# A change to a kernel

A Trainium2 kernel in Tile for eight cores. Each change is traced through the code before it is run; then its result is given, and at the end why.

## The inputs

From the reference program:

~~~python
D_MODEL = 1024
BATCH = 1
SEQ = 256
DEPTH = 1
GRID_W = 64
CTX_LEN = 256
HEAD_DIM = 64
RWKV_WIDTH = D_MODEL
RWKV_HEADS = RWKV_WIDTH // HEAD_DIM
DECAY_LORA = 64
ICLR_LORA = 64
GATE_LORA = 128
GN_EPS = 64e-5
NORM_EPS = 1e-12
CONV_WIDTH = D_MODEL
CONV_GROUPS = CONV_WIDTH // HEAD_DIM
CONV_K = 3
N_EXPERTS = 32
TOP_K = 4
D_FF = D_MODEL
SWIGLU_LIMIT = 7.0
SWIGLU_ALPHA = 1.702
MOE_BLOCK = 256
RMS_EPS = 1e-6
K_OFF = 0
V_OFF = K_OFF + RWKV_WIDTH
DECAY_OFF = V_OFF + RWKV_WIDTH
ICLR_OFF = DECAY_OFF + 2 * DECAY_LORA
STATE_COLS = ICLR_OFF + 2 * ICLR_LORA
R_OFF = STATE_COLS
GLORA_OFF = R_OFF + RWKV_WIDTH
SHIFT_COLS = GLORA_OFF + GATE_LORA
CONV_OFF = SHIFT_COLS
GATE_OFF = CONV_OFF + 3 * CONV_WIDTH
N_IN = GATE_OFF + 2 * D_MODEL
kernel_name = 'hybrid_rwkv7_shortconv_moe_diffusion_block'
~~~

The reference program's inputs, by name, type and shape, before any split over the cores:

~~~text
x: bfloat16 [1, 256, 1024]
c: bfloat16 [1, 1024]
ctx: bfloat16 [1, 256, 1024]
c_ctx: bfloat16 [1024]
w_ada: bfloat16 [1, 1024, 6144]
b_ada: bfloat16 [1, 6144]
norm_pre_mix: bfloat16 [1, 1024]
norm_post_mix: bfloat16 [1, 1024]
norm_pre_ffn: bfloat16 [1, 1024]
norm_post_ffn: bfloat16 [1, 1024]
w_in: bfloat16 [1, 1024, 8576]
mu_shift: bfloat16 [1, 3456]
w0: bfloat16 [1, 2, 1024]
w_decay_up: bfloat16 [1, 2, 64, 1024]
a0: bfloat16 [1, 2, 1024]
w_iclr_up: bfloat16 [1, 2, 64, 1024]
k_k: bfloat16 [1, 1024]
k_a: bfloat16 [1, 1024]
r_k: bfloat16 [1, 16, 64]
w_gate_up: bfloat16 [1, 128, 1024]
ln_x_w: bfloat16 [1, 1024]
ln_x_b: bfloat16 [1, 1024]
conv_w: bfloat16 [1, 3, 1024]
w_out: bfloat16 [1, 1024, 1024]
w_router: bfloat16 [1, 1024, 32]
b_router: bfloat16 [1, 32]
w_exp_in: bfloat16 [1, 32, 1024, 2048]
b_exp_in: bfloat16 [1, 32, 2048]
w_exp_out: bfloat16 [1, 32, 1024, 1024]
b_exp_out: bfloat16 [1, 32, 1024]
~~~

## The kernel

This version passes the check below. Parts that the changes do not touch are left out, as marked.

~~~python
import contextlib
import math
import numpy as np
import concourse.bass as bass
import concourse.tile as tile
from concourse import mybir
BF = mybir.dt.bfloat16
F16 = mybir.dt.float16
F32 = mybir.dt.float32
OP = mybir.AluOpType
AF = mybir.ActivationFunctionType
GROUPS = [list(range(8))]
CEXP = 0.5 * math.exp(-0.5)
LN16 = math.log(16.0)
LN32 = math.log(32.0)
NSLOT = 128
NPRE = 10
NPRE2 = 8
def input_shard_spec():
    a = ("core_a", "core_b", "hbm")
    return {
        "w_ada": (None, None, a), "b_ada": (None, a),
        "w_decay_up": (None, None, None, a), "w_iclr_up": (None, None, None, a),
        "w0": (None, None, a), "a0": (None, None, a),
        "k_k": (None, a), "k_a": (None, a), "r_k": (None, a, None),
        "w_gate_up": (None, None, a), "ln_x_w": (None, a), "ln_x_b": (None, a),
        "conv_w": (None, None, a), "w_out": (None, a, None),
        "w_exp_in": (None, a, None, None), "b_exp_in": (None, a, None),
        "w_exp_out": (None, a, None, None), "b_exp_out": (None, a, None),
    }
# ... lines 31 to 47 left out
def _sel_table():
    t = np.zeros((128, 8), np.float32)
    p = np.arange(128)
    for j in range(4):
        t[:, j] = p % 4 == j
    t[:, 4] = p % 2 == 0
    t[:, 5] = p % 2 == 1
    t[:, 6] = p < 64
    t[:, 7] = p >= 64
    return t
def kernel(tc, ins, outs):
    nc = tc.nc
    V, S, G, T, SY = nc.vector, nc.scalar, nc.gpsimd, nc.tensor, nc.sync
# ... lines 61 to 65 left out
    def cost(eng, o, fast=False):
        if not hasattr(o, "shape"):
            o = o.ap
        n = 1
        for v in o.shape[1:]:
            n *= v
        load[eng] += 0.04 + n * 0.00086 if eng == "S" else 0.06 + n * (0.0006 if fast else 0.00105)
    def tt(eng, o, a, b, op):
        if eng is V:
            cost("V", o, True)
        return eng.tensor_tensor(out=o, in0=a, in1=b, op=op)
    def ts(eng, o, a, s1, op0, s2=None, op1=None):
        if eng is V:
            cost("V", o, True)
        if op1 is None:
            return eng.tensor_scalar(out=o, in0=a, scalar1=s1, scalar2=None, op0=op0)
        return eng.tensor_scalar(out=o, in0=a, scalar1=s1, scalar2=s2, op0=op0, op1=op1)
    def stt(o, a, s, b, op0, op1):
        cost("V", o)
        return V.scalar_tensor_tensor(out=o, in0=a, scalar=s, in1=b, op0=op0, op1=op1)
    def act(o, i, f, **k):
        cost("S", o)
        return S.activation(o, i, f, **k)
    def mm(o, l, r, start=True, stop=True, **k):
        return T.matmul(o, l, r, start=start, stop=stop, **k)
    def evac(o, i, scale=None, eng=None):
        n = 1
        for v in o.shape[1:]:
            n *= v
        if eng == "S" or eng is None and load["S"] + n * 0.00086 <= load["V"] + n * 0.00105:
            cost("S", o)
            return S.activation(o, i, AF.Copy) if scale is None else act(o, i, AF.Copy, scale=scale)
        cost("V", o)
        return V.tensor_copy(o, i) if scale is None else V.tensor_scalar(out=o, in0=i, scalar1=scale, scalar2=None, op0=OP.mult)
    def after(a, b):
        tc.add_manual_dep(a.ins, b.ins.name, mybir.DependencyInfo(mybir.DependencyClass.NoSync, mybir.DependencyReason.DATA), reason="issue order")
    def rebalance():
        load["V"] = load["S"] = 0.0
    w1 = ins["w_exp_in"][0]
    w2 = ins["w_exp_out"][0]
    with tc.tile_pool(name="glob", bufs=1) as gp, tc.tile_pool(name="wexp", bufs=NPRE) as wp, contextlib.ExitStack() as octx:
        cst = gp.tile([128, 20, 128], F16, name="cst")
        ident = cst[:, C_ID, :]
        x2T = gp.tile([128, 8, 32], F32, name="x2T")
        g2n = gp.tile([128, 8], F32, name="g2n")
        h2all = gp.tile([128, 2, 1024], F16, name="h2all")
        gall = gp.tile([128, 2, 4], F32, name="gall")
        wchunks = {}
        def wsrc(e, part):
            if part < 4:
                fo = 1024 * (part % 2) + 512 * (part // 2)
                return w1[e, :, fo:fo + 512] if isinstance(e, int) else w1[e, :, fo:fo + 512].rearrange("o k f -> (o k) f")
            fo = 512 * (part - 4)
            return w2[e, :, fo:fo + 512] if isinstance(e, int) else w2[e, :, fo:fo + 512].rearrange("o k f -> (o k) f")
        def load_chunk(e, part, wp_=None, behind=None):
            t = (wp_ or wp).tile([128, 8, 512], BF, name="wc", tag="wc")
            if behind is not None:
                V.tensor_copy(t[:, 0, 0:1], behind)
            SY.dma_start(t[:], wsrc(e, part).rearrange("(k p) f -> p k f", p=128))
            wchunks[e, part] = t
        with contextlib.ExitStack() as mctx:
            mp = mctx.enter_context(tc.tile_pool(name="mix", bufs=1))
            pp = mctx.enter_context(tc.tile_pool(name="psm", bufs=8, space=bass.MemoryType.PSUM))
            mgc = tc.tile_pool(name="mixg", bufs=1, side="right")
            mgp = mgc.__enter__()
            mwc = tc.tile_pool(name="mixw", bufs=1)
            mw_ = mwc.__enter__()
            mac = tc.tile_pool(name="mixa", bufs=1)
            ma = mac.__enter__()
            def bank(dt=F32):
                return pp.tile([128, 512 if dt == F32 else 1024], dt, name="bk", tag="bk")
            prm = mp.tile([128, 128], BF, name="prm")
            rows = {}
            nrow = [0]
            def prow(key, ap, n, eng):
                rows[key] = nrow[0]
                eng.dma_start(prm[nrow[0]:nrow[0] + n, :], ap)
                nrow[0] += n
# ... lines 144 to 147 left out
            wada = ma.tile([128, 8, 768], BF, name="wada", tag="big")
            xt = ma.tile([128, 4, 1024], BF, name="xt")
            xo = mp.tile([32, 1024], BF, name="xo")
            sel = mp.tile([128, 8], F32, name="sel")
            def load_ada(q):
                SY.dma_start(wada[:, 4 * q:4 * q + 4, :],
                             ins["w_ada"][0, 512 * q:512 * q + 512, :].rearrange("(k p) f -> p k f", p=128))
# ... lines 155 to 160 left out
            CC = nrow[0]
# ... lines 162 to 175 left out
            CA = nrow[0]
            wz = {}
            wv = ins["w_in"][0].rearrange("(k p) f -> p k f", p=128)
            wdu = ma.tile([128, 128], BF, name="wdu")
            wiu = ma.tile([128, 128], BF, name="wiu")
            wgu = ma.tile([128, 128], BF, name="wgu")
            def load_z(nm):
                _, off, sh = [b for b in blocks if b[0] == nm][0]
                w = 256 if nm == "lwa" else 128
                t = wz[nm] if nm in wz else (mgp if nm in ("gc", "xin", "ga", "gbr", "gb") else ma).tile([128, 8, w], BF, name="wz_" + nm)
                SY.dma_start(t[:], wv[:, :, bass.ds(off + pid * 128, 128)] if sh else wv[:, :, off:off + w])
                wz[nm] = t
            load_z("k")
            idb = mp.tile([128, 128], BF, name="idb")
            V.tensor_copy(idb[:], ident)
            pc = mp.tile([128, 128], F32, name="pc")
            def col(key, k=0, n=1):
                return pc[:, rows[key] + k:rows[key] + k + n]
            def pcols(a, b):
                pt = bank(BF)
                T.transpose(pt[:, :b], prm[:b, :], idb[:b, :b])
                V.tensor_copy(pc[:, a:b], pt[:, a:b])
            pcols(0, CC)
            sil = ma.tile([128, 8, 2], F16, name="sil")
            tnh = ma.tile([128, 16], F32, name="tnh")
# ... lines 201 to 207 left out
            modm = ma.tile([128, 6, 2], F32, name="modm")
            ts(V, modm[:], psm[:, :12].rearrange("p (i s) -> p i s", s=2), 0.5, OP.mult)
            tt(V, modm[:], modm[:], col("bada", 0, 6).unsqueeze(2).to_broadcast([128, 6, 2]), OP.add)
            moda = gp.tile([128, 8, 12], F32, name="moda")
# ... lines 212 to 215 left out
            gate_t = ma.tile([128, 8, 256], BF, name="wz_lwa")
# ... lines 217 to 234 left out
            NR = nrow[0]
            for c in range(2):
                SY.dma_start(xo[16 * c:16 * c + 16, :], ins["x"][0, bass.ds(pid * 16 + 128 * c, 16), :])
            wo = mp.tile([128, 1024], BF, name="wo")
            SY.dma_start(wo[:], ins["w_out"][0])
            wr = mp.tile([128, 8, 32], BF, name="wr")
            G.dma_start(wr[:], ins["w_router"][0].rearrange("(k p) e -> p k e", p=128))
            br = mp.tile([1, 32], BF, name="br")
# ... lines 243 to 246 left out
            gs = mp.tile([128, 8, 2], F32, name="gs")
            for s_ in range(2):
                gs_inst = stt(gs[:, :, s_], mall[:, 8:16, s_], 1.0, col("npm", 0, 8), OP.add, OP.mult)
            nhalf = mp.tile([128, 8], F32, name="nhalf")
            V.memset(nhalf[:], -0.5)
            ss = mp.tile([128, 4], F32, name="ss")
            junk = ma.tile([128, 1024], F16, name="junk")
            rst = mp.tile([128, 4], F32, name="rst")
            dg = ma.tile([128, 4, 128], F16, name="dg")
            bx = ma.tile([128, 2, 6], F32, name="bx")
            ba = ma.tile([128, 2], F32, name="ba")
# ... lines 258 to 272 left out
            hTx = mgp.tile([128, 8, 256], F16, name="hTx")
            hTc = ma.tile([128, 8, 256], F16, name="hTc")
# ... lines 275 to 280 left out
            def zblock(nm, n, w0=0):
                ps = bank()
                sk = dict(skip_group_check=True)
                for k in range(8):
                    if n == 512:
                        mm(ps[:, :256], wz[nm][:, k, w0:w0 + 128], hTc[:, k, :], k == 0, False, **sk)
                    mm(ps[:, n - 256:n], wz[nm][:, k, w0:w0 + 128], hTx[:, k, :], k == 0 and n == 256, k == 7, **sk)
                return ps
            Dm = {}
            def shift_mats(nm, eng):
                n = 256 if nm in ("r", "lg") else 512
                D = ma.tile([128, 7, 128], F16, name="D_" + nm)
                msc = ma.tile([128, 7], F32, name="msc_" + nm)
# ... lines 294 to 305 left out
            def zraw(nm, n, w0=0, key=None):
                ps = zblock(nm, n, w0)
                z16 = ma.tile([128, 512], F16, name="z16", tag="z16", bufs=3)
                evac(z16[:, :n], ps[:, :n])
                return z16, n, key or nm
            def shift(zz):
                z16, n, nm = zz
                D = Dm[nm]
# ... lines 314 to 327 left out
            hw0 = mp.tile([128, 4], F32, name="hw0")
            ts(V, hw0[:, 0:2], col("w0", 0, 2), 0.5, OP.mult)
            ts(V, hw0[:, 2:4], col("a0", 0, 2), 0.5, OP.mult)
            cka = mp.tile([128, 1], F32, name="cka")
            ts(V, cka[:], col("k_a"), -1.0, OP.mult, 2.0, OP.add)
            bls = mp.tile([128, 2], F32, name="bls")
            V.memset(bls[:, 0:1], -LN16)
            V.memset(bls[:, 1:2], -LN32)
            b16 = mp.tile([128, 1], F32, name="b16")
            V.memset(b16[:], LN16)
            smask = ma.tile([128, 512], F32, name="smask")
# ... lines 339 to 341 left out
            for d in range(2):
                dl = ma.tile([128, 16], F32, name=f"dl{d}")
# ... lines 344 to 346 left out
            k16 = mw_.tile([128, 512], F16, name="k16")
            v16 = mw_.tile([128, 512], F16, name="v16")
            r16 = mw_.tile([128, 256], F16, name="r16")
            la16 = ma.tile([128, 512], F16, name="la16")
            tl16 = ma.tile([128, 512], F16, name="tl16")
            sg16 = ma.tile([128, 256], F16, name="sg16")
            sel2 = sel[:, 6:8]
            scr = ma.tile([128, 6, 512], F32, name="scr", tag="big")
            ep = mp.tile([128, 2, 16], F32, name="ep")
            At, Bt, Kt, Rt, kd2, ex, tas = [], [], [], [], [], [], []
            dcs = {}
            def decay_a(d):
# ... lines 359 to 363 left out
                C = scr[:, 2 + d, :]
# ... lines 365 to 367 left out
                mc = ma.tile([128, 16], F32, name=f"mc{d}")
                lc = ma.tile([128, 16], F32, name=f"lc{d}")
# ... lines 370 to 383 left out
            def decay_b(d):
                C, Dx = dcs[d]
                eA = ma.tile([128, 512], F16, name=f"eA{d}")
                eB = ma.tile([128, 512], F16, name=f"eB{d}")
                eR = ma.tile([128, 256], F16, name=f"eR{d}")
# ... lines 389 to 398 left out
            def iclr(d):
                pa = bank()
                mm(pa[:], wiu[64 * d:64 * d + 64, :], la16[64 * d:64 * d + 64, :])
                ta = ma.tile([128, 512], F16, name=f"ta{d}")
                act(ta[:], pa[:], AF.Tanh, scale=0.5, bias=hw0[:, 2 + d:3 + d])
                kd = mw_.tile([128, 512], F16, name=f"kd{d}")
                act(kd[:], ta[:], AF.Identity, scale=col("k_a"), bias=cka[:])
                tt(V, kd[:], kd[:], k16[:], OP.mult)
                tas.append(ta)
                kd2.append(kd)
            raw = {}
            for nm in ("gc", "xin", "gb", "ga", "gbr"):
                raw[nm] = mw_.tile([128, 256], F16, name="raw_" + nm)
            def gate_block(nm):
                psl = zblock(nm, 256)
                if nm in ("ga", "gbr"):
                    act(raw[nm][:], psl[:, :256], AF.Tanh, scale=0.5)
                else:
                    evac(raw[nm][:], psl[:, :256], eng="S")
            zlw = zraw("lwa", 512, 0, "lw")
            zk = zraw("k", 512)
# ... lines 420 to 425 left out
            ksq = ma.tile([128, 512], F32, name="ksq")
            act(ksq[:], psk[:], AF.Square, scale=col("k_k"))
            evac(k16[:], psk[:], eng="S")
            kq = ma.tile([128, 512], F16, name="kq")
            ts(G, kq[:], k16[:], col("k_k"), OP.mult)
            psl = shift(zla)
            evac(la16[:], psl[:], eng="S")
            pss = bank()
            for i in range(4):
                mm(pss[:, 2 * i:2 * i + 2], ksq[:, 128 * i:128 * i + 128], sel2)
            kn = mw_.tile([128, 8], F32, name="kn")
# ... lines 437 to 445 left out
            psv = shift(zv)
            evac(v16[:], psv[:], eng="S")
            kne = ma.tile([128, 8, 64], F16, name="kne")
            V.tensor_copy(kne[:], kn[:].unsqueeze(2).to_broadcast([128, 8, 64]))
            psn = bank()
            for i in range(4):
                mm(psn[:, 128 * i:128 * i + 128], kne[:, 2 * i:2 * i + 2, :].rearrange("p h c -> p (h c)"), ident)
            kk16 = mw_.tile([128, 512], F16, name="kk16")
            tt(V, kk16[:], psn[:], kq[:], OP.mult)
            psr = shift(zr)
            evac(r16[:], psr[:, :256], eng="S")
            for d in range(2):
                eA, eB, eR = ex[d]
                at = mw_.tile([128, 512], F16, name=f"at{d}")
                bt = mw_.tile([128, 512], F16, name=f"bt{d}")
                kt = mw_.tile([128, 512], F16, name=f"kt{d}")
                rt = mw_.tile([128, 256], F16, name=f"rt{d}")
                tt(V, at[:], kk16[:], eA[:], OP.mult)
                stt(bt[:], tas[d][:], 1.0, kk16[:], OP.add, OP.mult)
                tt(V, bt[:], bt[:], eB[:], OP.mult)
                tt(V, kt[:], kd2[d][:], eB[:], OP.mult)
# ... lines 467 to 470 left out
            psl = shift(zlg)
            act(sg16[:], psl[:, :256], AF.Tanh, scale=0.5)
            ts(G, sg16[:], sg16[:], 0.5, OP.mult, 0.5, OP.add)
            pcols(CA, NR)
            g1n = mp.tile([128, 8], F32, name="g1n")
            tt(V, g1n[:], mall[:, 16:24, 0], col("npo", 0, 8), OP.mult)
            gs2 = mp.tile([128, 8], F32, name="gs2")
            stt(gs2[:], mall[:, 32:40, 0], 1.0, col("npf", 0, 8), OP.add, OP.mult)
            tt(V, g2n[:], mall[:, 40:48, 0], col("nqf", 0, 8), OP.mult)
            sh2 = mall[:, 24:32, 0]
            psg = bank()
            mm(psg[:, :256], wgu[:], sg16[:])
            gg = mw_.tile([128, 256], F16, name="gg")
            evac(gg[:], psg[:, :256], eng="S")
            epsc = gp.tile([128, 2], F32, name="epsc")
            G.memset(epsc[:, 0:1], 1e-6)
            G.memset(epsc[:, 1:2], 64e-5 / 256)
            dum = gp.tile([128, 2], F32, name="dum")
# ... lines 489 to 496 left out
            cv = mw_.tile([128, 256], F16, name="cv")
            bvl = raw["ga"]
            rb = raw["xin"]
            rkc = mp.tile([128, 1], F32, name="rkc")
            def branch_a():
                u16 = raw["gc"]
                tt(V, u16[:], u16[:], raw["xin"][:], OP.mult)
                ts(V, cv[:], u16[:], col("conv", 1), OP.mult)
                stt(cv[:, 1:], u16[:, :255], col("conv", 0), cv[:, 1:], OP.mult, OP.add)
            def branch_b():
                u16 = raw["gc"]
                stt(cv[:, :255], u16[:, 1:], col("conv", 2), cv[:, :255], OP.mult, OP.add)
                tt(V, cv[:], raw["gb"][:], cv[:], OP.mult)
                stt(cv[:], raw["gbr"][:], 1.0, cv[:], OP.add, OP.mult)
            def branch_c():
                stt(gg[:], raw["ga"][:], 1.0, gg[:], OP.add, OP.mult)
                ts(V, rkc[:], col("r_k"), 0.25, OP.mult)
                tt(V, rb[:], kd2[0][:, 256:], kd2[1][:, 256:], OP.add)
                stt(rb[:], rb[:], rkc[:], r16[:], OP.mult, OP.mult)
            def branch_d():
                psb = bank()
                mm(psb[:, :256], cst[:, C_BLK, :], rb[:])
                tt(V, bvl[:], psb[:, :256], v16[:, 256:], OP.mult)
                stt(bvl[:], bvl[:], col("ln_x_b"), gg[:], OP.add, OP.mult)
                tt(V, cv[:], cv[:], bvl[:], OP.add)
                ts(V, gg[:], gg[:], col("ln_x_w"), OP.mult)
            mac.__exit__(None, None, None)
            mkc = tc.tile_pool(name="mixk", bufs=1, reuse_waits="tile")
            mk_ = mkc.__enter__()
            mbc = tc.tile_pool(name="mixb", bufs=1, reuse_waits="tile")
            mb_ = mbc.__enter__()
            RHS = mk_.tile([128, 2, 2, 4, 128], F16, name="RHS")
            Btok = mk_.tile([128, 2, 4, 128], F16, name="Btok")
            Ktok = mk_.tile([128, 2, 4, 128], F16, name="Ktok")
            Vtok = mk_.tile([128, 4, 128], F16, name="Vtok")
            def tok_v():
                pv = bank(F16)
                for i in range(4):
                    T.transpose(pv[:, 128 * i:128 * i + 128], v16[:, 128 * i:128 * i + 128], ident)
                evac(Vtok[:].rearrange("p i c -> p (i c)"), pv[:, :512], eng="S")
            def tok(d, which):
                src = (At, Bt, Kt)[which][d]
                pv = bank(F16)
                for i in range(4):
                    T.transpose(pv[:, 128 * i:128 * i + 128], src[:, 128 * i:128 * i + 128], ident)
                if which == 0:
                    evac(RHS[:, :, d, :, 0:64], pv[:, :512].rearrange("p (i h c) -> p h i c", i=4, h=2), eng="S")
                else:
                    evac((None, Btok, Ktok)[which][:, d, :, :].rearrange("p i c -> p (i c)"), pv[:, :512], eng="S")
            rebalance()
            nWZ = mk_.tile([128, 2, 2, 4, 128], F16, name="nWZ")
            PT = mk_.tile([128, 2, 2, 2, 128], F16, name="PT")
            QT = mk_.tile([128, 2, 2, 2, 128], F16, name="QT")
            GT = mk_.tile([128, 2, 2, 128], F16, name="GT")
            M16 = mk_.tile([128, 2, 16, 64], F16, name="M16")
            N16 = mk_.tile([128, 2, 16, 64], F16, name="N16")
            S0 = mk_.tile([128, 2, 16, 64], F16, name="S0")
            I4 = ident.unsqueeze(1).to_broadcast([128, 4, 128])
            sk = dict(skip_group_check=True)
            def cm(c0, flip=False):
                m_ = cst[:, c0 + 1:c0 - 1:-1, :] if flip else cst[:, c0:c0 + 2, :]
                return m_.unsqueeze(2).to_broadcast([128, 2, 2, 128])
            def masked(o, ps, c0, flip=False, eng=V):
                return tt(eng, o, ps, cm(c0, flip), OP.mult)
            def v4(ps):
                return ps[:].rearrange("p (d i c) -> p d i c", d=2, i=2)
            def qn(ap4):
                return ap4.rearrange("p d i c -> p (d i c)")
            def q4(t, q):
                return t[:, q // 2, q % 2, :]
            units = {}
            def tl4(nm, ph, h, bufs=1):
                return mb_.tile([128, 2, 2, 128], F16, name=f"{nm}{h}{ph}", tag=f"{nm}{h}{ph}", bufs=bufs)
            last_x = [None]
            def unit_a(ph, h):
                hs = slice(64 * h, 64 * h + 64)
                psA = bank()
                for q in range(4):
                    d, ii = q // 2, q % 2
                    sl = slice(128 * (2 * ph + ii), 128 * (2 * ph + ii) + 128)
                    mm(psA[:, 128 * q:128 * q + 128], At[d][hs, sl], Bt[d][hs, sl])
                Lm = tl4("Lm", ph, h)
                masked(Lm[:], v4(psA), C_STR)
# ... lines 580 to 587 left out
                X = tl4("X", ph, h, 2)
                last_x[0] = tt(G, X[:].rearrange("p d i c -> p (d i) c"), X1[:].rearrange("p d i c -> p (d i) c"), I4, OP.add)
                units.setdefault(ph, {})[h] = [Lm, X1, X, None, ofs]
            def unit_of(ph, h, lv):
                after(masked(units[ph][h][4][lv][:], units[ph][h][0][:], C_OFF + 2 + 2 * lv, eng=G), last_x[0])
            def unit_t(ph, h):
                u = units[ph][h]
                psT = bank(F16)
                for q in range(4):
                    T.transpose(psT[:, 128 * q:128 * q + 128], q4(u[1], q), ident)
                Y = tl4("Y", ph, h, 2)
                tt(V, Y[:].rearrange("p d i c -> p (d i) c"), psT[:, :512].rearrange("p (q c) -> p q c", q=4), I4, OP.add)
                u[3] = Y
            def unit_b(ph, h):
                hs = slice(64 * h, 64 * h + 64)
                psB = bank()
                for q in range(4):
                    d, ii = q // 2, q % 2
                    sl = slice(128 * (2 * ph + ii), 128 * (2 * ph + ii) + 128)
                    mm(psB[:, 128 * q:128 * q + 128], Kt[d][hs, sl], At[d][hs, sl])
                Bm = tl4("Bm", ph, h)
                masked(Bm[:], v4(psB), C_STR, flip=True)
                return Bm
            def unit_v(ph, h, Bm):
                hs = slice(64 * h, 64 * h + 64)
                psV = bank()
                for q in range(4):
                    mm(psV[:, 64 * q:64 * q + 64], q4(Bm, q), Vtok[:, 2 * ph + q % 2, hs])
                evac(RHS[:, h, :, 2 * ph:2 * ph + 2, 64:128], psV[:, :256].rearrange("p (d i c) -> p d i c", d=2, i=2))
            def level_e(ph, lv):
                for h in range(2):
                    u = units[ph][h]
                    psE = bank()
                    for q in range(4):
                        mm(psE[:, 128 * q:128 * q + 128], q4(u[4][lv], q), q4(u[3], q))
                    E = tl4("E", ph, h, 1)
                    tt(V, E[:].rearrange("p d i c -> p (d i) c"), psE[:].rearrange("p (q c) -> p q c", q=4), I4, OP.add)
                    u.append(E)
            def level_xy(ph, lv):
                for h in range(2):
                    u = units[ph][h]
                    E = u.pop()
                    X = u[2]
                    psY = bank()
                    for q in range(4):
                        mm(psY[:, 128 * q:128 * q + 128], q4(X, q), q4(E, q))
                    Yn = tl4("Y", ph, h, 2)
                    evac(qn(Yn[:]), psY[:])
                    if lv < 3:
                        psX = bank()
                        for q in range(4):
                            mm(psX[:, 128 * q:128 * q + 128], q4(E, q), q4(X, q))
                        Xn = tl4("X", ph, h, 2)
                        evac(qn(Xn[:]), psX[:])
                        u[2] = Xn
                    u[3] = Yn
            def apply_t(ph):
                for h in range(2):
                    Y = units[ph][h][3]
                    psW = bank()
                    for q in range(4):
                        mm(psW[:, 128 * q:128 * q + 128], q4(Y, q), RHS[:, h, q // 2, 2 * ph + q % 2, :])
                    evac(nWZ[:, h, :, 2 * ph:2 * ph + 2, :], psW[:].rearrange("p (d i c) -> p d i c", d=2, i=2), -1.0)
            def pq(h):
                hs = slice(64 * h, 64 * h + 64)
                psP, psQ = bank(), bank()
                for q in range(4):
                    d, ii = q // 2, q % 2
                    sl = slice(256 + 128 * ii, 384 + 128 * ii)
                    rs = slice(128 * ii, 128 * ii + 128)
                    mm(psP[:, 128 * q:128 * q + 128], Bt[d][hs, sl], Rt[d][hs, rs])
                    mm(psQ[:, 128 * q:128 * q + 128], Kt[d][hs, sl], Rt[d][hs, rs])
                masked(PT[:, h], v4(psP), C_INC)
                masked(QT[:, h], v4(psQ), C_INC)
            def chunk_mn(ph, j):
                js = slice(32 * j, 32 * j + 32)
                psM, psN = bank(), bank()
                mm(psM[:, :256].rearrange("p (q c) -> p q c", q=4), ident, cst[:, C_ST16, 0:64].unsqueeze(1).to_broadcast([128, 4, 64]), True, False, **sk)
                for h in range(2):
                    hs = slice(64 * h, 64 * h + 64)
                    for q in range(4):
                        d, i = q // 2, 2 * ph + q % 2
                        mm(psM[hs, 64 * q:64 * q + 64], nWZ[js, h, d, i, 0:64], Btok[js, d, i, hs], False, True, tile_position=(32 * j, 64 * h), **sk)
                        mm(psN[hs, 64 * q:64 * q + 64], Ktok[js, d, i, hs], Vtok[js, i, hs], True, False, tile_position=(32 * j, 64 * h))
                        mm(psN[hs, 64 * q:64 * q + 64], Btok[js, d, i, hs], nWZ[js, h, d, i, 64:128], False, True, tile_position=(32 * j, 64 * h))
                for t_, p_ in ((M16, psM), (N16, psN)):
                    tv = t_[:].rearrange("p d (i j) c -> p d i j c", j=4)
                    evac(tv[:, :, 2 * ph:2 * ph + 2, j, :], p_[:, :256].rearrange("p (d i c) -> p d i c", d=2, i=2))
            orders = [list(range(16)), list(range(7, -1, -1)) + list(range(15, 7, -1))]
            def chain(step):
                for d in range(2):
                    c, cn = orders[d][step], orders[d][step + 1]
                    if step == 0:
                        ts(V, S0[:, d, cn, :], N16[:, d, c, :], ep[:, d, c:c + 1], OP.mult)
                        continue
                    pS = bank()
                    mm(pS[:, :64], ident, N16[:, d, c, :], True, False, **sk)
                    for h in range(2):
                        hs = slice(64 * h, 64 * h + 64)
                        mm(pS[hs, :64], M16[hs, d, c, :], S0[hs, d, c, :], False, h == 1, tile_position=(64 * h, 64 * h), **sk)
                    if d == 0:
                        ts(V, S0[:, d, cn, :], pS[:, :64], ep[:, d, c:c + 1], OP.mult)
                    else:
                        act(S0[:, d, cn, :], pS[:, :64], AF.Copy, scale=ep[:, d, c:c + 1])
            def gt():
                psG = bank()
                for d in range(2):
                    mm(psG[:, 256 * d:256 * d + 256], ident, Rt[d][:], d == 0, False, **sk)
                for h in range(2):
                    hs = slice(64 * h, 64 * h + 64)
                    for q in range(4):
                        d, ii = q // 2, q % 2
                        mm(psG[hs, 128 * q:128 * q + 128], nWZ[:, h, d, 2 + ii, 0:64], PT[:, h, d, ii, :], False, True, **sk)
                evac(GT[:].rearrange("p d i c -> p (d i c)"), psG[:])
            gate_block("gb")
            for h in range(2):
# ... lines 704 to 711 left out
            for h in range(2):
                unit_a(1, h)
            for ph, lv in ((0, 2), (0, 3), (1, 1), (1, 2), (1, 3)):
                for h in range(2):
                    unit_of(ph, h, lv)
            tok_v()
            for h in range(2):
                unit_t(1, h)
            tok(0, 0)
            tok(1, 0)
            level_xy(0, 0)
            b0 = [unit_b(0, h) for h in range(2)]
            level_e(0, 1)
            level_xy(0, 1)
            for h in range(2):
# ... lines 727 to 737 left out
            tok(1, 2)
            level_xy(1, 1)
            apply_t(0)
            level_e(1, 2)
            chunk_mn(0, 0)
            chunk_mn(0, 3)
            chain(0)
            b1 = [unit_b(1, h) for h in range(2)]
            level_xy(1, 2)
            chunk_mn(0, 1)
            chunk_mn(0, 2)
            level_e(1, 3)
            chain(1)
            for h in range(2):
                unit_v(1, h, b1[h])
            level_xy(1, 3)
            chain(2)
            apply_t(1)
            mbc.__exit__(None, None, None)
            mgc.__exit__(None, None, None)
            act(dum[:, 0:1], raw["gbr"][:, 0:1], AF.Abs_reciprocal_sqrt)
            wp2 = octx.enter_context(tc.tile_pool(name="wexp2", bufs=NPRE2, side="right", reuse_waits="tile"))
            for e, p_ in order[NPRE:NPRE + NPRE2 - 1]:
                load_chunk(e, p_, wp2)
            chain(3)
            chain(4)
            chunk_mn(1, 0)
            chain(5)
            chunk_mn(1, 3)
            chain(6)
            chunk_mn(1, 1)
            chain(7)
            chunk_mn(1, 2)
            py = [bank(), bank()]
            pyv = [p_[:, :128].rearrange("p (i c) -> p i c", i=2) for p_ in py]
            def y_intra(h, ii):
                hs = slice(64 * h, 64 * h + 64)
                for d in range(2):
                    mm(pyv[h][:, ii, :], QT[:, h, d, ii, :], Vtok[:, 2 + ii, hs], d == 0 and ii == 0, False, **sk)
                    mm(pyv[h][:, ii, :], PT[:, h, d, ii, :], nWZ[:, h, d, 2 + ii, 64:128], False, False, **sk)
            def y_state(step):
                for d in range(2):
                    c = orders[d][step] - 8
                    ii, j = c // 4, c % 4
                    for h in range(2):
                        hs = slice(64 * h, 64 * h + 64)
                        mm(pyv[h][32 * j:32 * j + 32, ii, :], GT[hs, d, ii, 32 * j:32 * j + 32], S0[hs, d, 8 + c, :],
                           False, step == 15 and d == 1, tile_position=(64 * h, 32 * j), **sk)
            fill = [lambda: pq(0), lambda: pq(1), gt, lambda: (y_intra(0, 0), y_intra(0, 1), branch_a(), branch_b()), lambda: (y_intra(1, 0), y_intra(1, 1), branch_c(), branch_d())]
            for step in range(8, 15):
                chain(step)
                if fill:
                    fill.pop(0)()
                else:
                    for s_ in (range(8, 14) if step == 13 else (14,)):
                        y_state(s_)
            y_state(15)
            bst = mk_.tile([128, 2, 2, 6], F32, name="bst")
            bag = mk_.tile([128, 2, 2, 2], F32, name="bag")
            rsd = mk_.tile([128, 2, 2], F32, name="rsd")
            yn = mk_.tile([128, 2, 128], F16, name="yn")
            for ii in range(2):
# ... lines 800 to 809 left out
            for ii in range(2):
                T.transpose(pyt[:, 128 * ii:128 * ii + 128], yn[:, ii, :], ident)
            mg = mp.tile([128, 256], F16, name="mg")
            tt(V, mg[:], pyt[:, :256], gg[:], OP.mult)
# ... lines 814 to 816 left out
            md_ = mctx.enter_context(tc.tile_pool(name="mixc", bufs=1, reuse_waits="tile"))
            mo_ = octx.enter_context(tc.tile_pool(name="moei", bufs=1, side="right", reuse_waits="tile"))
            binT = mo_.tile([128, 4, 128], BF, name="binT")
            G.memset(binT[:], 0.0)
            SY.dma_start(binT[:16], ins["b_exp_in"][0].rearrange("e (r p) -> r e p", p=128))
            boT = mo_.tile([128, 4, 128], BF, name="boT")
            G.memset(boT[:], 0.0)
            SY.dma_start(boT[:8], ins["b_exp_out"][0].rearrange("e (r p) -> r e p", p=128))
            idb16 = mo_.tile([128, 16], BF, name="idb16")
            G.tensor_copy(idb16[:], cst[:, C_ID, :16])
            onb = mo_.tile([128, 1], BF, name="onb")
            G.memset(onb[:], 1.0)
            x2o = mo_.tile([32, 1024], F16, name="x2o")
            gsu = [mo_.tile([128, 3, 512], F16, name=f"gsu{i}") for i in range(2)]
            yTs = mo_.tile([128, 8, NSLOT], F16, name="yTs")
            for t_ in gsu + [yTs]:
                G.memset(t_[:], 0.0)
            mxs = md_.tile([128, 8, 8, 32], F16, name="mxs")
            mxr = md_.tile([128, 8, 256], F16, name="mxr")
            for dp in range(4):
                po = bank()
                for dd in range(2):
                    dt = 2 * dp + dd
                    mm(po[:, 256 * dd:256 * dd + 256], wo[:, 128 * dt:128 * dt + 128], mg[:])
                evac(mxs[:, :, 2 * dp:2 * dp + 2, :].rearrange("p s d (c q) -> p (d c) s q", c=2), po[:].rearrange("p (j s q) -> p j s q", j=4, s=8), 0.5, eng="SV"[dp % 2])
            with tc.collective(replica_groups=GROUPS, shared_outs=[mxr[:]], sems=1, stream="mix") as cc:
                cc.remote_dma_broadcast_einops(mxr[:], mxs[:].rearrange("p s d t -> p s (d t)"), remote_sem=cc.sems[0], rearrange="R p S f -> S p R f")
                cc.wait_inc(cc.sems[0], 16, acquire=[mxr[:]])
            xoT = md_.tile([128, 8, 32], F32, name="xoT")
# ... lines 846 to 849 left out
            def colrms(pool, pbank, src, nm):
                sq = pool.tile([128, 256], BF, name="sq" + nm)
                act(sq[:], src, AF.Square)
                p1 = pbank()
                for k in range(8):
                    mm(p1[:, :32], cst[:, C_ONE, :], sq[:, 32 * k:32 * k + 32], k == 0, k == 7)
                rc = pool.tile([128, 32], F32, name="rc" + nm)
                act(rc[:], p1[:, :32], AF.Abs_reciprocal_sqrt, scale=1.0 / 1024, bias=epsc[:, 0:1])
                return rc, rc[:].unsqueeze(1).to_broadcast([128, 8, 32])
            def kb(ap):
                return ap.unsqueeze(2).to_broadcast([128, 8, 32])
            wide = cst[:, 0:4, :].rearrange("p a b -> p (a b)")
            wr32 = md_.tile([128, 8, 32], F32, name="wr32")
            V.tensor_copy(wr32[:], wr[:])
            def warm(n, t_=None):
                t_ = [bank(), bank()]
                for i in range(n):
                    mm(t_[i % 2][:], ident, wide)
            warm(7)
            pmx = bank()
            for r in range(8):
                mm(pmx[:, :256], ident, mxr[:, r, :], r == 0, r == 7)
            pmv = pmx[:, :256].rearrange("p (k t) -> p k t", k=8)
            _, rb1 = colrms(md_, bank, pmx[:, :256], "a")
# ... lines 874 to 878 left out
            x2h = md_.tile([128, 8, 32], F16, name="x2h")
            G.tensor_copy(x2h[:], x2T[:])
            h2T = md_.tile([128, 8, 32], F32, name="h2T")
# ... lines 882 to 884 left out
            h2h = md_.tile([128, 8, 32], F16, name="h2h")
            V.tensor_copy(h2h[:], h2T[:])
            act(dum[0:32, 1:2], rc2[0:32, 0:1], AF.Exp, scale=0.0)
            pl = bank()
            mm(pl[:32, :32], cst[0:1, C_ONE, :32], br[:], True, False)
            for k in range(8):
                mm(pl[:32, :32], h2T[:, k, :], wr32[:, k, :], False, k == 7)
            ptk = [bank(F16), bank(F16)]
            for k in range(8):
                lt = T.transpose(ptk[k // 4][:32, 128 * (k % 4):128 * (k % 4) + 128], h2h[:, k, :], ident)
            pwm = [bank(), bank()]
            for i in range(2):
                after(mm(pwm[i % 2][:], ident, wide), lt)
            px2 = [bank(F16), bank(F16)]
            for k in range(8):
                after(T.transpose(px2[k // 4][:32, 128 * (k % 4):128 * (k % 4) + 128], x2h[:, k, :], ident), lt)
            for i in range(4):
                after(mm(pwm[i % 2][:], ident, wide), lt)
            mx8 = md_.tile([32, 8], F32, name="mx8")
            gte = md_.tile([32, 32], F32, name="gte")
            gsm = md_.tile([32, 1], F32, name="gsm")
            h2o = md_.tile([32, 1024], F16, name="h2o")
            V.max(mx8[:], pl[:32, :32])
            ts(V, gte[:], pl[:32, :32], mx8[:, 0:1], OP.subtract)
            e_ = act(gte[:], gte[:], AF.Exp)
            h_ = act(h2o[:, 0:512], ptk[0][:32, 0:512], AF.Copy)
            after(h_, e_)
            after(act(dum[0:32, 0:1], mx8[:, 0:1], AF.Sigmoid, scale=0.0), h_)
            V.tensor_copy(h2o[:, 512:], ptk[1][:32, 0:512])
            stt(gte[:], pl[:32, :32], mx8[:, 3:4], gte[:], OP.is_ge, OP.mult)
            V.reduce_sum(gsm[:], gte[:], axis=mybir.AxisListType.X)
            V.reciprocal(gsm[:], gsm[:])
# ... lines 917 to 926 left out
        with tc.tile_pool(name="moe", bufs=1, reuse_waits="tile") as ep_, tc.tile_pool(name="pse", bufs=1, space=bass.MemoryType.PSUM) as pq:
            rebalance()
            def bank2(dt=F32):
                return pq.tile([128, 512 if dt == F32 else 1024], dt, name="bq", tag="bq", bufs=2)
            pxt = [pq.tile([128, 512], F32, name=f"pxt{i}") for i in range(2)]
            pgt = [pq.tile([128, 512], F32, name=f"pgt{i}") for i in range(4)]
            for e, p_ in order[NPRE + NPRE2:]:
                load_chunk(e, p_)
            msk4 = ep_.tile([128, 2, 4], F16, name="msk4")
            ts(V, msk4[:], gall[:], 0.0, OP.is_gt)
# ... lines 937 to 939 left out
            mm(pp_[:, 0:4], cst[:, C_TRI, :], msk4[:, 0, :])
            mm(pp_[:, 4:8], cst[:, C_TRI, :], msk4[:, 1, :], True, False)
            mm(pp_[:, 4:8], cst[:, C_ONE, :], msk4[:, 0, :], False, True)
            cnt = ep_.tile([1, 5], mybir.dt.int32, name="cnt")
            ts(V, cnt[:, 0:4], pp_[0:1, 8:12], float(NSLOT), OP.min, 1.0, OP.max)
            V.tensor_reduce(cnt[:, 4:5], pp_[0:1, 8:12], axis=mybir.AxisListType.X, op=OP.max)
            ET = mybir.EngineType
# ... lines 947 to 949 left out
            def shapes(e):
                one, slots, four = cregs[T]
                return T.move_shape([T.shape_register(3 * e + i) for i in range(3)],
                                    [[(one, nreg[e]), (one, one), (one, one), (one, one)],
                                     [(one, nreg[e]), (slots, four), (one, one), (one, one)],
                                     [(0, nreg[e]), (one, four), (one, one), (one, one)]])
            def shapes2(e):
                for q_ in (V, S):
                    one, slots, four = cregs[q_]
                    q_.move_shape([q_.shape_register(e)], [[(one, nreg[e]), (slots, four), (one, one), (one, one)]])
            shapes(0)
            def dv(q_, e, ap):
                return ap.rearrange("p (f s) -> p f s", f=4).shape_from_register(q_.shape_register(e))
            pos = ep_.tile([128, 2, 4], F32, name="pos")
            stt(pos[:].rearrange("p c e -> p (c e)"), pp_[:, :8], 1.0, msk4[:].rearrange("p c e -> p (c e)"), OP.add, OP.mult)
            ts(V, pos[:], pos[:], -1.0, OP.add)
            Sel = ep_.tile([128, 2, 4, NSLOT], BF, name="Sel")
            SelT = ep_.tile([128, 4, 256], F16, name="SelT")
            iota = cst[:, C_IOTA, :]
            def select(e, p_):
                for c in range(2):
                    i_ = ts(V, Sel[:, c, e, :], iota, p_(c), OP.is_equal)
                return i_
            def select_t(e):
                sg = ep_.tile([128, 2, NSLOT], F16, name="SelG", tag="SelG", bufs=2)
                pt_ = bank2(F16)
                for c in range(2):
                    ts(V, sg[:, c, :], iota, pos[:, c, e:e + 1], OP.is_equal, gall[:, c, e:e + 1], OP.mult)
                    T.transpose(pt_[:, 128 * c:128 * c + 128], sg[:, c, :], ident)
                evac(SelT[:, e, :], pt_[:, :256], eng="S")
            ye = ep_.tile([128, 4, 1024], F16, name="ye")
            xes = {}
            def gather(e):
                xe = ep_.tile([128, 8, NSLOT], BF, name="xe", tag="xe", bufs=2)
                sr = T.shape_register(3 * e)
                for hf in range(2):
                    for kk in range(4):
                        k = 4 * hf + kk
                        for c in range(2):
                            mm(pxt[hf][:, 128 * kk:128 * kk + 128].shape_from_register(sr), h2all[:, c, 128 * k:128 * k + 128], Sel[:, c, e, :].shape_from_register(sr), c == 0, c == 1, **sk)
                    q_, ov = (V, S)[hf], xe[:, 4 * hf:4 * hf + 4, :].rearrange("p k s -> p (k s)")
                    if hf == 0:
                        V.tensor_copy(dv(V, e, ov), dv(V, e, pxt[hf][:]))
                    else:
                        S.activation(dv(S, e, ov), dv(S, e, pxt[hf][:]), AF.Copy)
                xes[e] = xe
            acs = {}
            sigs = []
            def gate_up(e, hf):
                xe = xes[e]
                if hf == 0:
                    acs[e] = ep_.tile([128, 8, NSLOT], BF, name="ac", tag="ac", bufs=2)
                s1, s2, s3 = (T.shape_register(3 * e + i) for i in range(3))
                g_, s_, u_ = (gsu[hf][:, i, :] for i in range(3))
                for w in range(2):
                    pg = pgt[2 * hf + w]
                    qt = 2 * w + hf
                    mm(pg[:].rearrange("p (f s) -> p f s", f=4).shape_from_register(s2), binT[:, e, :], idb16[:, 4 * qt:4 * qt + 4].unsqueeze(2).to_broadcast([128, 4, 128]).shape_from_register(s3), True, False, **sk)
                    for ff in range(4):
                        for k in range(8):
                            mm(pg[:, 128 * ff:128 * ff + 128].shape_from_register(s1), wchunks[e, 2 * hf + w][:, k, 128 * ff:128 * ff + 128], xe[:, k, :].shape_from_register(s1), False, k == 7, **sk)
                    if w == 0:
                        ts(V, dv(V, e, g_), dv(V, e, pg[:]), 7.0, OP.min)
                        sigs.append(S.activation(dv(S, e, s_), dv(S, e, g_), AF.Sigmoid, scale=1.702))
                    else:
                        ts(V, dv(V, e, u_), dv(V, e, pg[:]), 7.0, OP.min, -7.0, OP.max)
                        ts(V, dv(V, e, u_), dv(V, e, u_), 1.0, OP.add)
                tt(V, u_, u_, g_, OP.mult)
                tt(V, acs[e][:, 4 * hf:4 * hf + 4, :].rearrange("p k s -> p (k s)"), u_, s_, OP.mult)
            def down(e):
                sr = T.shape_register(3 * e)
                for n in range(2):
                    py = bank2()
                    s2, s3 = T.shape_register(3 * e + 1), T.shape_register(3 * e + 2)
                    mm(py[:].rearrange("p (f s) -> p f s", f=4).shape_from_register(s2), boT[:, e, :], idb16[:, 4 * n:4 * n + 4].unsqueeze(2).to_broadcast([128, 4, 128]).shape_from_register(s3), True, False, **sk)
                    for dd in range(4):
                        dt = 4 * n + dd
                        for f in range(8):
                            mm(py[:, 128 * dd:128 * dd + 128].shape_from_register(sr), wchunks[e, 4 + n][:, f, 128 * dd:128 * dd + 128], acs[e][:, f, :].shape_from_register(sr), False, f == 7, **sk)
                    ov = yTs[:, 4 * n:4 * n + 4, :].rearrange("p k s -> p (k s)")
                    if n == 0:
                        V.tensor_copy(dv(V, e, ov), dv(V, e, py[:]))
                    else:
                        S.activation(dv(S, e, ov), dv(S, e, py[:]), AF.Copy)
            def down_t(e):
                for n in range(2):
                    pt_ = bank2(F16)
                    for dd in range(4):
                        T.transpose(pt_[:, 128 * dd:128 * dd + 128], yTs[:, 4 * n + dd, :], ident)
                    evac(ye[:, e, 512 * n:512 * n + 512], pt_[:, :512], eng="VS"[n])
            wp2_row = ep_.tile([1, 2048], BF, name="brow", tag="y4")
            borow = ep_.tile([1, 1024], BF, name="borow", tag="z2")
# ... lines 1042 to 1052 left out
            def rest():
                wb = [p_.tile([128, 8, 512], BF, name="wc", tag="wc") for p_ in (wp, wp, wp, wp, wp2, wp2)]
                sc, sd = (wp2.tile([128, 4096], F16, name="wc", tag="wc") for _ in range(2))
                brow = wp2_row[:]
                with tc.For_i(0, 4, 1) as ei:
# ... lines 1058 to 1062 left out
                    pg2 = ep_.tile([128, 2, 2], F32, name="pg2")
# ... lines 1064 to 1124 left out
            fxs = ep_.tile([128, 8, 8, 32], F16, name="fxs", tag="x4")
            fxr = ep_.tile([128, 8, 256], F16, name="fxr")
# ... lines 1127 to 1151 left out
            sqc = ep_.tile([128, 256], BF, name="sqc")
            act(sqc[:], pmx[:, :256], AF.Square)
            fo16 = ep_.tile([128, 8, 32], F16, name="fo16")
# ... lines 1155 to 1158 left out
            rcc = ep_.tile([32, 1], F32, name="rcc")
            act(rcc[:], prs[:32, 0:1], AF.Abs_reciprocal_sqrt, scale=1.0 / 1024, bias=epsc[:32, 0:1])
            oo = ep_.tile([32, 1024], BF, name="oo", tag="z2")
# ... lines 1162 to 1167 left out
            oall = ep_.tile([128, 2, 1024], BF, name="oall", tag="x4")
# ... lines 1169 to 1176 left out
~~~

## The check

Each version is built for the chip and then run in the instruction-level simulator with its race detector on. The run must end, and the outputs must be finite and agree with the reference within bounds. A version can fail by a data race, a semaphore race, a deadlock, NaN or inf, wrong values, a read of memory that it has not written, or a refusal by the build. The simulator fills memory that was never written with NaN and refuses most reads of bytes that still belong to an earlier tile. Tile gives a tile its slot at its first write; tiles of one tag take their slots in the order in which the code first writes them, while other ready work may be reordered; a deadlock over slots is found when the kernel is built.

## Change 1, to the kernel above

~~~diff
--- before.py
+++ after.py
@@ -648,15 +648,18 @@
                     for q in range(4):
                         mm(psW[:, 128 * q:128 * q + 128], q4(Y, q), RHS[:, h, q // 2, 2 * ph + q % 2, :])
                     evac(nWZ[:, h, :, 2 * ph:2 * ph + 2, :], psW[:].rearrange("p (d i c) -> p d i c", d=2, i=2), -1.0)
-            def pq(h):
+            pqs = {}
+            def pq_mm(h):
                 hs = slice(64 * h, 64 * h + 64)
-                psP, psQ = bank(), bank()
+                psP, psQ = pqs[h] = bank(), bank()
                 for q in range(4):
                     d, ii = q // 2, q % 2
                     sl = slice(256 + 128 * ii, 384 + 128 * ii)
                     rs = slice(128 * ii, 128 * ii + 128)
                     mm(psP[:, 128 * q:128 * q + 128], Bt[d][hs, sl], Rt[d][hs, rs])
                     mm(psQ[:, 128 * q:128 * q + 128], Kt[d][hs, sl], Rt[d][hs, rs])
+            def pq_mask(h):
+                psP, psQ = pqs[h]
                 masked(PT[:, h], v4(psP), C_INC)
                 masked(QT[:, h], v4(psQ), C_INC)
             def chunk_mn(ph, j):
@@ -670,25 +673,21 @@
                         mm(psM[hs, 64 * q:64 * q + 64], nWZ[js, h, d, i, 0:64], Btok[js, d, i, hs], False, True, tile_position=(32 * j, 64 * h), **sk)
                         mm(psN[hs, 64 * q:64 * q + 64], Ktok[js, d, i, hs], Vtok[js, i, hs], True, False, tile_position=(32 * j, 64 * h))
                         mm(psN[hs, 64 * q:64 * q + 64], Btok[js, d, i, hs], nWZ[js, h, d, i, 64:128], False, True, tile_position=(32 * j, 64 * h))
-                for t_, p_ in ((M16, psM), (N16, psN)):
-                    tv = t_[:].rearrange("p d (i j) c -> p d i j c", j=4)
-                    evac(tv[:, :, 2 * ph:2 * ph + 2, j, :], p_[:, :256].rearrange("p (d i c) -> p d i c", d=2, i=2))
+                mv = M16[:].rearrange("p d (i j) c -> p d i j c", j=4)
+                nv = N16[:].rearrange("p d (i j) c -> p d i j c", j=4)
+                ev = ep[:].rearrange("p d (i j) -> p d i j", j=4)[:, :, 2 * ph:2 * ph + 2, j].unsqueeze(3).to_broadcast([128, 2, 2, 64])
+                evac(mv[:, :, 2 * ph:2 * ph + 2, j, :], psM[:, :256].rearrange("p (d i c) -> p d i c", d=2, i=2), eng="S")
+                tt(V, nv[:, :, 2 * ph:2 * ph + 2, j, :], psN[:, :256].rearrange("p (d i c) -> p d i c", d=2, i=2), ev, OP.mult)
             orders = [list(range(16)), list(range(7, -1, -1)) + list(range(15, 7, -1))]
             def chain(step):
                 for d in range(2):
                     c, cn = orders[d][step], orders[d][step + 1]
-                    if step == 0:
-                        ts(V, S0[:, d, cn, :], N16[:, d, c, :], ep[:, d, c:c + 1], OP.mult)
-                        continue
+                    st = N16[:, d, orders[d][0], :] if step == 1 else S0[:, d, c, :]
                     pS = bank()
-                    mm(pS[:, :64], ident, N16[:, d, c, :], True, False, **sk)
                     for h in range(2):
                         hs = slice(64 * h, 64 * h + 64)
-                        mm(pS[hs, :64], M16[hs, d, c, :], S0[hs, d, c, :], False, h == 1, tile_position=(64 * h, 64 * h), **sk)
-                    if d == 0:
-                        ts(V, S0[:, d, cn, :], pS[:, :64], ep[:, d, c:c + 1], OP.mult)
-                    else:
-                        act(S0[:, d, cn, :], pS[:, :64], AF.Copy, scale=ep[:, d, c:c + 1])
+                        mm(pS[hs, :64], M16[hs, d, c, :], st[hs], tile_position=(64 * h, 64 * h))
+                    stt(S0[:, d, cn, :], pS[:, :64], ep[:, d, c:c + 1], N16[:, d, c, :], OP.mult, OP.add)
             def gt():
                 psG = bank()
                 for d in range(2):
@@ -715,8 +714,10 @@
                 for h in range(2):
                     unit_of(ph, h, lv)
             tok_v()
+            pq_mm(0)
             for h in range(2):
                 unit_t(1, h)
+            pq_mask(0)
             tok(0, 0)
             tok(1, 0)
             level_xy(0, 0)
@@ -741,7 +742,6 @@
             level_e(1, 2)
             chunk_mn(0, 0)
             chunk_mn(0, 3)
-            chain(0)
             b1 = [unit_b(1, h) for h in range(2)]
             level_xy(1, 2)
             chunk_mn(0, 1)
@@ -759,15 +759,6 @@
             wp2 = octx.enter_context(tc.tile_pool(name="wexp2", bufs=NPRE2, side="right", reuse_waits="tile"))
             for e, p_ in order[NPRE:NPRE + NPRE2 - 1]:
                 load_chunk(e, p_, wp2)
-            chain(3)
-            chain(4)
-            chunk_mn(1, 0)
-            chain(5)
-            chunk_mn(1, 3)
-            chain(6)
-            chunk_mn(1, 1)
-            chain(7)
-            chunk_mn(1, 2)
             py = [bank(), bank()]
             pyv = [p_[:, :128].rearrange("p (i c) -> p i c", i=2) for p_ in py]
             def y_intra(h, ii):
@@ -783,14 +774,40 @@
                         hs = slice(64 * h, 64 * h + 64)
                         mm(pyv[h][32 * j:32 * j + 32, ii, :], GT[hs, d, ii, 32 * j:32 * j + 32], S0[hs, d, 8 + c, :],
                            False, step == 15 and d == 1, tile_position=(64 * h, 32 * j), **sk)
-            fill = [lambda: pq(0), lambda: pq(1), gt, lambda: (y_intra(0, 0), y_intra(0, 1), branch_a(), branch_b()), lambda: (y_intra(1, 0), y_intra(1, 1), branch_c(), branch_d())]
-            for step in range(8, 15):
-                chain(step)
-                if fill:
-                    fill.pop(0)()
-                else:
-                    for s_ in (range(8, 14) if step == 13 else (14,)):
-                        y_state(s_)
+            chain(3)
+            pq_mm(1)
+            pq_mask(1)
+            chain(4)
+            chunk_mn(1, 0)
+            branch_a()
+            branch_b()
+            branch_c()
+            branch_d()
+            chain(5)
+            chunk_mn(1, 3)
+            chain(6)
+            chunk_mn(1, 1)
+            gt()
+            chain(7)
+            chunk_mn(1, 2)
+            chain(8)
+            y_intra(0, 0)
+            y_intra(0, 1)
+            chain(9)
+            y_intra(1, 0)
+            y_intra(1, 1)
+            chain(10)
+            y_state(8)
+            chain(11)
+            y_state(9)
+            y_state(10)
+            chain(12)
+            y_state(11)
+            chain(13)
+            y_state(12)
+            y_state(13)
+            chain(14)
+            y_state(14)
             y_state(15)
             bst = mk_.tile([128, 2, 2, 6], F32, name="bst")
             bag = mk_.tile([128, 2, 2, 2], F32, name="bag")
~~~

### Trace

1. The hunks, in the diff's order.
 - `pq` becomes `pq_mm` (two banks, kept in `pqs[h]`) and `pq_mask` (writes `PT`, `QT`).
 - `chunk_mn`: the `psM` copy is fixed to ScalarE. The `psN` evacuation becomes a VectorE multiply by a broadcast of `ep`.
 - `chain`: the step 0 branch, the identity matmul and the ScalarE form go. `stt` adds `N16`. At step 1 the state is read from `N16`.
 - `pq_mm(0)` and `pq_mask(0)` are placed around `unit_t(1, h)`.
 - `chain(0)` is removed.
 - Steps 3 to 15, `gt`, the branches, `y_intra` and `y_state` get an explicit order; `fill` and its loop go.

2. Algebra of `chain`. Before: `S0[cn] = (N[c] + M[c]·S0[c])·ep[c]`. Now `N16[c]` holds `N[c]·ep[c]`, and `stt(S0[:, d, cn, :], pS[:, :64], ep[:, d, c:c + 1], N16[:, d, c, :], OP.mult, OP.add)` gives `M·S·ep + N·ep`. These are equal, provided that `N16` has no other reader expecting the unscaled value. The printed readers are only in `chain`: the `stt` and `st`. The removed identity matmul was the third.

3. Step 0. Old `chain(0)` wrote `S0[cn] = N16[c]·ep[c]` with c = 0 (d=0) and 7 (d=1), into cn = 1 and 6. Does anything still read `S0[:,0,1]` or `S0[:,1,6]`, now unwritten? `chain(1)` has c = 1 and 6, but takes `st = N16[:, d, orders[d][0], :]`, that is chunks 0 and 7, already scaled. `chain(2)` reads S0 chunks 2 and 5, written by `chain(1)` as `orders[d][2]`. `y_state` reads `S0[hs, d, 8 + c, :]`, chunks 8 to 15 only. The unwritten rows have no reader.

4. Chunks before use. `(i j)` with j=4 makes chunk 4i+j. `chunk_mn(0, 0)` fills 0 and 4, `(0, 3)` fills 3 and 7, `(0, 1)` fills 1 and 5, `(0, 2)` fills 2 and 6, all before `chain(1)`. `chain(7)` uses 7 and 0. `chain(8)` uses c = 8 and 15, from `chunk_mn(1, 0)` (8, 12) and `chunk_mn(1, 3)` (11, 15). All four `chunk_mn(1, ·)` calls, through `chunk_mn(1, 2)`, stand before `chain(8)`. `chain(14)` uses 14 and 9, written by `(1, 2)` and `(1, 1)`. Every trip finds M16 and N16 written.

5. The `ep` operand. `ep[:].rearrange("p d (i j) -> p d i j", j=4)[:, :, 2 * ph:2 * ph + 2, j]` is [128,2,2]; `unsqueeze(3)` and the broadcast give [128,2,2,64], matching the output and `psN` view. Three free dims fit the three-dimensional patterns of a two-tensor VectorE op. Only `psN` lies in PSUM, `ep` being SBUF, which meets the limit of one PSUM tensor input in the Trainium skill's page "PSUM — Partial Sum Buffer". The output is fp16 in SBUF, so the narrow PSUM write hazard there does not arise. All operands start at partition 0, so no quadrants differ.

6. Is all of `ep` written? Old `chain` read `ep[:, 0, 0..14]` and, for d=1, every chunk but 8. `chunk_mn(1, 3)` now also reads `ep[:, 0, 15]`, and `chunk_mn(1, 0)` reads `ep[:, 1, 8]`. The writer is not in the printed lines; `decay_a` and `decay_b` are partly left out. The related tiles `mc`, `lc` and `dl` are all `[128, 16]`, the same width as one `ep` row, which suggests a whole-row write, yet the line is unseen. This remains a small open risk.

7. PSUM in `chain`. Two matmuls with default start and stop go to `pS[hs, :64]`, `tile_position=(64 * h, 64 * h)`. Does the h=1 start destroy h=0's data? The PSUM page has `first_mm` clear bits, not data, and only in the quadrants written: 0 and 1 for h=0, 2 and 3 for h=1. Neither accumulates afterwards. The two are different row tiles in one bank; could they collide? The same page records the measured error for row tiles meeting in one bank and quadrant, and these quadrants are disjoint; but it also quotes AWS's broader statement that different row tiles may not access one bank at once. The old h pair had exactly these positions and output ranges, back to back, so the change adds no new pair of row tiles to a bank. All 128 rows of `pS[:, :64]` are written before `stt` reads them. `M16[hs]`, `st[hs]` and the output partitions agree with the position.

8. `stt` operands: PSUM fp32, a [128,1] fp32 scalar, SBUF fp16. One PSUM tensor, legal. Rounding: `N·ep` is now rounded to fp16 before the fp32 sum, where `N` was rounded before. Could scaling lose range? A product too small for fp16 would previously have been about as small inside `S0`, itself fp16, so the absolute error is of the same order. Likely no new overflow is introduced where the old scaled `S0` fitted.

9. `chunk_mn` matmuls are unchanged: the identity start on `psM`, and per q a start followed by its own accumulate on `psN`. With one q completed before the next start, clearing bits does no harm. ScalarE reads `psM` and VectorE reads `psN`; they are separate tiles, so separate banks.

10. `pq_mm(0)` reads `Bt`, `Kt`, `Rt`, built in the decay loop before `mac` closes. It holds two of eight banks across two `unit_t` calls. Could that starve the slots? `unit_t` needs one bank each, freed by a VectorE add that does not depend on `pq_mask(0)`; the masks follow on VectorE and need only the `pq_mm` matmuls. No cycle forms. `PT` and `QT` are written earlier than before, over memory of `mixa`, whose accesses all stand before its exit, so a wait on them points backwards only.

11. Order of `pq`, `gt` and `y`. `pq_mask(1)` stands before `gt()`, which needs `PT` for both h. `nWZ` chunks 2 and 3 come from `apply_t(1)`, before `mbc` closes. `GT` is written before `y_state(8)`. `y_intra(0, ·)` and `y_intra(1, ·)` each open their bank with the start at d=0, ii=0 over 128 partitions, before the first `y_state`. `py` is made early, but a slot is taken at first write, so the two banks are held only from after `chain(8)`; six remain and `chain` uses two.

12. `y_state(s)` needs the S0 that `chain(s-1)` wrote: 8 comes after `chain(10)`, 9 and 10 after `chain(11)`, 11 after `chain(12)`, 12 and 13 after `chain(13)`, 14 and 15 after `chain(14)`. All of 8 to 15 are covered once.

13. Branches a, b, c, d keep their order, so `rb` overwriting `raw["xin"]` in c follows its read in a, and `bvl` overwriting `raw["ga"]` in d follows its read in c. Are all raw tiles written by then? `gate_block` reads weights in `mgp`, which closes before `chain(3)`, and the branches come after `chain(4)`. Both `gg` and `rkc` have their producers first. The name `pq` is rebound later by the `with` of the expert part; no printed call to the removed function remains.

14. Weighing. The recurrence is preserved, the chunk order holds on every trip, and no slot cycle appears. The riskiest new access is `st = N16[:, d, orders[d][0], :]` in place of the unwritten S0 rows, closed by the scaled write `tt(V, nv[:, :, 2 * ph:2 * ph + 2, j, :], ..., ev, OP.mult)` for chunks 0 and 7. What remains open is the unseen write of the last `ep` columns, which would show as an unwritten read. The forecast is a pass.

Verdict before the run: it passes the check (chance of passing: 86 in 100).

### Result

The version passed the check.

## Why change 1 passed

A near version read memory that it had not written, or went out of bounds:

~~~text
concourse.bass_interp.WorkerFailure: Worker process crashed during simulation: 1 (exit code 1), 2 (exit code 1), 3 (exit code 1), 4 (exit code 1), 5 (exit code 1), 6 (exit code 1), 7 (exit code 1), 8 (exit code 1)
Worker 1 raised RuntimeError: Attempt to read data for psum tensor bk_1491 (id: 123) accessed memory that's potentially conflicting with
- bk_1655 (line 136, id: 143)
(The other workers' errors are in this exception's `raised`, and on stderr.)
~~~

From that version to this one:

~~~diff
--- before.py
+++ after.py
@@ -795,8 +795,8 @@
             y_intra(0, 1)
             chain(9)
-            y_state(8)
-            chain(10)
             y_intra(1, 0)
             y_intra(1, 1)
+            chain(10)
+            y_state(8)
             chain(11)
             y_state(9)
~~~

The easiest place to break was the accumulation in `py[1]`. `y_state` walks both heads and issues every matmul with start False; the flag `step == 15 and d == 1` is only its stop. So `pyv[1]` must first be opened by the start in `y_intra(1, 0)`, where `d == 0 and ii == 0`. The passing order keeps this: `y_intra(1, 0)` and `y_intra(1, 1)` stand before `y_state(8)`.

The near version differs only there. It issues `y_state(8)` before `chain(10)` and before `y_intra(1, ·)`. Its h=1 matmuls are then the first writes of `py[1]`, and they accumulate onto a bank that an earlier tile used. The message fits: a read for psum tensor `bk_1491` touches memory of `bk_1655`. Likely `bk_1491` is `py[1]`, created early but given a slot at its first write, and `bk_1655` a later-created bank; the message does not name the pair.

The rule is from the skill page on PSUM: a matmul without `first_mm` accumulates where the bit is set. The refusal is the checker's. On a chip (not run), the later start would overwrite the ii=0 columns and clear the bank's bits, so the first write to the ii=1 columns would overwrite too, and the contribution of step 8 for h=1 would be lost.

The trace in hindsight. The forecast was right. Step 11 decided it: `y_intra(0, ·)` and `y_intra(1, ·)` open their banks "before the first `y_state`". Step 14 nevertheless ranked `st = N16[...]` as the riskiest access, not this order.

Step 11 is false in "the two banks are held only from after `chain(8)`; six remain": `py[0]` is first written after `chain(8)`, leaving seven, and `py[1]` only after `chain(9)`, leaving six. The conclusion stands. Step 2 miscounts the old readers of `N16`: besides the identity matmul, the removed step 0 `ts` read it; its conclusion stands too.

Since the check fails a read of unwritten memory, the result settles step 6's doubt for the simulator: the columns `ep[:, 0, 15]` and `ep[:, 1, 8]` are written. That step rested on left-out lines. Step 7 leaned on the old pair's identical positions; a simulator pass does not settle that for the chip.

To carry over. When accumulating matmuls without a start are reordered among fill work, check for each PSUM tile, head by head, that the matmul carrying the start is issued before the first accumulating one.
